# A change to a kernel

A Trainium2 kernel in raw Bass. Each change is traced through the code before it is run; then its result is given, and at the end why.

## The inputs

From the reference program:

~~~python
D_MODEL = 1024
BATCH = 1
SEQ = 512
DEPTH = 2
N_MIXERS = 2
ROPE_THETA = 500000.0
RMS_EPS = 1e-6
Q_BLOCK = 128
MLA_HEADS = 16
MLA_NOPE = 128
MLA_ROPE = 64
MLA_V = 128
MLA_QK = MLA_NOPE + MLA_ROPE
MLA_Q_LORA = 384
MLA_KV_LORA = 256
MLA_IN = MLA_Q_LORA + MLA_KV_LORA + MLA_ROPE + MLA_HEADS * MLA_V
NSA_HEADS = 16
NSA_GROUPS = 4
NSA_HPG = NSA_HEADS // NSA_GROUPS
NSA_DK = 96
NSA_DV = 64
NSA_ROT = NSA_DK // 4
CMP_LEN = 32
CMP_STRIDE = 16
SEL_LEN = 64
N_SELECT = 16
WINDOW = 512
NSA_Q_BLOCK = 64
SEL_FORCE = 1e4
NSA_SIZES = (NSA_HEADS * NSA_DK,
             NSA_GROUPS * NSA_DK, NSA_GROUPS * NSA_DV,
             NSA_GROUPS * NSA_DK, NSA_GROUPS * NSA_DV,
             NSA_GROUPS * NSA_DK, NSA_GROUPS * NSA_DV,
             3 * NSA_HEADS, NSA_HEADS * NSA_DV)
NSA_IN = sum(NSA_SIZES)
kernel_name = "hybrid_mla_nsa_gated_trunk"
_drawn_inputs = setup_inputs
def setup_inputs(seed: int = 0) -> dict:
    key = jax.random.key(seed)
    k = jax.random.split(key, 24)
    n_mla = (DEPTH + N_MIXERS - 1) // N_MIXERS
    n_nsa = (DEPTH + N_MIXERS - 2) // N_MIXERS
    def dense(kk, shape):
        return jax.random.normal(kk, shape, jnp.float32) * shape[-2] ** -0.5
    def gain(kk, shape):
        return 1.0 + 0.05 * jax.random.normal(kk, shape, jnp.float32)
    x = jax.random.normal(k[0], (BATCH, SEQ, D_MODEL), jnp.float32)
    offsets = jax.random.randint(k[1], (BATCH, 1), 0, 1024, dtype=jnp.int32)
    positions = offsets + jnp.arange(SEQ, dtype=jnp.int32)[None, :]
    return {
        "x": x,
        "positions": positions,
        "norm_g": gain(k[2], (DEPTH, D_MODEL)),
        "mla_w_in": dense(k[3], (n_mla, D_MODEL, MLA_IN)),
        "mla_g_cq": gain(k[4], (n_mla, MLA_Q_LORA)),
        "mla_w_uq": dense(k[5], (n_mla, MLA_Q_LORA, MLA_HEADS * MLA_QK)),
        "mla_g_ckv": gain(k[6], (n_mla, MLA_KV_LORA)),
        "mla_w_ukv": dense(k[7], (n_mla, MLA_KV_LORA, MLA_HEADS * (MLA_NOPE + MLA_V))),
        "mla_g_q": gain(k[8], (n_mla, MLA_QK)),
        "mla_g_k": gain(k[9], (n_mla, MLA_QK)),
        "mla_w_out": dense(k[10], (n_mla, MLA_HEADS * MLA_V, D_MODEL)),
        "nsa_w_in": dense(k[11], (n_nsa, D_MODEL, NSA_IN)),
        "nsa_g_q": gain(k[12], (n_nsa, NSA_DK)),
        "nsa_g_k": gain(k[13], (n_nsa, 3, NSA_DK)),
        "nsa_pe_k": 0.02 * jax.random.normal(k[14], (n_nsa, CMP_LEN, NSA_DK), jnp.float32),
        "nsa_w1_k": dense(k[15], (n_nsa, CMP_LEN * NSA_DK, NSA_DK)),
        "nsa_w2_k": dense(k[16], (n_nsa, NSA_DK, NSA_DK)),
        "nsa_pe_v": 0.02 * jax.random.normal(k[17], (n_nsa, CMP_LEN, NSA_DV), jnp.float32),
        "nsa_w1_v": dense(k[18], (n_nsa, CMP_LEN * NSA_DV, NSA_DV)),
        "nsa_w2_v": dense(k[19], (n_nsa, NSA_DV, NSA_DV)),
        "nsa_w_out": dense(k[20], (n_nsa, NSA_HEADS * NSA_DV, D_MODEL)),
    }
def setup_inputs(seed=0):
    import zlib
    import numpy as np
    out = dict(_drawn_inputs(seed))
    spreads = {}
    factors = {'norm_g': 3.798,
     'mla_g_cq': 8.0,
     'mla_g_ckv': 7.961,
     'mla_g_q': 8.0,
     'mla_g_k': 8.0,
     'nsa_g_q': 8.0,
     'nsa_g_k': 8.0,
     'nsa_pe_k': 8.0,
     'nsa_pe_v': 64.0}
    for name, (base, spread) in spreads.items():
        noise = np.random.default_rng([zlib.crc32(name.encode()), seed]).standard_normal(out[name].shape)
        drawn = base * np.exp(spread * noise) if base else spread * noise
        out[name] = __import__('jax').numpy.asarray(drawn.astype(out[name].dtype))
    for name, factor in factors.items():
        out[name] = (out[name] * factor).astype(out[name].dtype)
    return out
~~~

## The kernel

This version passes the check below. Parts that the changes do not touch are left out, as marked.

~~~python
from contextlib import ExitStack
import numpy as np
import concourse.bass as bass
from concourse import mybir
F32 = mybir.dt.float32
F32R = mybir.dt.float32r
BF16 = mybir.dt.bfloat16
I32 = mybir.dt.int32
ACT = mybir.ActivationFunctionType
ALU = mybir.AluOpType
AX = mybir.AxisListType
P = 128
# ... lines 13 to 21 left out
QK = NOPE + ROPE
# ... lines 23 to 30 left out
G, HPG, DK, DV = 4, 4, 96, 64
# ... lines 32 to 39 left out
CVW = G * (DK + DV)
DV1 = DV + 1
KS, VS, KW, VW = 0, G * DK, G * (DK + DV1), G * (2 * DK + DV1)
# ... lines 43 to 46 left out
KP = 4
CW = 512
# ... lines 49 to 55 left out
        self.eng, self.sem, self.n, self.base = eng, sem, 0, 0
# ... lines 57 to 70 left out
def trunk(nc, x, positions, inv_freq, norm_g, mla_w_in, mla_g_cq, mla_w_uq, mla_g_ckv, mla_w_ukv,
          mla_g_q, mla_g_k, mla_w_out, nsa_w_in, nsa_g_q, nsa_g_k, nsa_pe_k, nsa_w1_k, nsa_w2_k,
          nsa_pe_v, nsa_w1_v, nsa_w2_v, nsa_w_out, out):
    with ExitStack() as whole:
        names = set()
        def sem(name):
            assert name not in names
            names.add(name)
            return whole.enter_context(nc.semaphore(name))
# ... lines 80 to 97 left out
        w_raw = [keep(f"w_raw{s}", [P, KP, CW]) for s in range(2)]
        w_hi = [keep(f"w_hi{s}", [P, KP, CW], F32R) for s in range(2)]
        w_lo = [keep(f"w_lo{s}", [P, KP, CW], F32R) for s in range(2)]
# ... lines 101 to 120 left out
        with ExitStack() as layer:
            z_sb = at_slab("z_sb", 0, [P, NT, ZZ])
            with ExitStack() as ctx:
# ... lines 124 to 212 left out
                at_raw = lambda r, c: w_raw[r][:, :, c * HALF:(c + 1) * HALF]
# ... lines 214 to 218 left out
                h_half = lambda k, t: (h_hi[:, k * KP:(k + 1) * KP, t * HALF:(t + 1) * HALF],
                                       h_lo[:, k * KP:(k + 1) * KP, t * HALF:(t + 1) * HALF])
# ... lines 221 to 252 left out
                for b, c0 in ((1, KS), (2, KW)):
                    for t in range(NT):
                        item.append((kvr[:, t, c0:c0 + G * DK], gk1[:, b, :], t, G))
                item.append((kcmp[:, :], gk1[:, 0, :], NT, 1))
                for g in range(G):
# ... lines 258 to 264 stand in the diff
                small_in, w1k_in, w1v_in, spread = sem("small_in"), sem("w1k_in"), sem("w1v_in"), sem("spread")
                pe_turned, pe_copied, kc_turned, kc_copied, vc_turned, vc_copied = (sem(n) for n in (
                    "pe_turned", "pe_copied", "kc_turned", "kc_copied", "vc_turned", "vc_copied"))
                hidk_done, hidv_done, bias_copied, hidden, cmp_done, cmp_out, cleared = (sem(n) for n in (
                    "hidk_done", "hidv_done", "bias_copied", "hidden", "cmp_done", "cmp_out", "cleared"))
# ... lines 270 to 272 left out
                    "kt_turned", "kt_hi", "kt_lo", "gate_act", "pool_m"))
                OUT_PIECES, OUT_J = 8, 4
                KV_CHUNKS, KV_W = 4, (2 * CVW + CVW + GW) // 4
                mid = [(mla_w_out[0], j * KP, c * CW, CW) for c in range(2) for j in range(OUT_J)]
                in_cols = ([(QW + c * KV_W, KV_W) for c in range(KV_CHUNKS)] + [(c * CW, CW) for c in range(QW // CW)]
# ... lines 278 to 283 stand in the diff
                    tile_of = [(0, (0, 1)), (1, (0, 1)), (2, (0,)), (2, (1,)), (3, (0,)), (3, (1,))]
                    left_of = lambda j: SEQ - j * P
                    at_of, cols = {}, 0
                    for j, branches in block_of:
# ... lines 288 to 324 left out
                    def sync(sp):
                        rows = nsa_w_out[0].rearrange("(k p) c -> p k c", p=P)
                        for g in range(2, 2 * OC):
                            sp.wait_ge(w_lo_made, g - 1)
                            k0, c0 = g % 2 * KP, g // 2 * CW
                            sp.dma_start(w_raw[g % 2][:, :, :], rows[:, k0:k0 + KP, c0:c0 + CW]).then_inc(w_landed[g % 2], 16)
# ... lines 331 to 336 left out
                    def tensor(pe):
# ... lines 338 to 397 left out
                        def start_scores(n):
                            pe.wait_ge(q_lo, n + 1)
                            if n == 0:
                                pe.wait_ge(n_left, NT * NIN)
# ... lines 402 to 433 left out
                        def values(n, i):
# ... lines 435 to 440 left out
                            for b in range(2):
                                c0 = (VS, VW)[b] + n // HPG * DV1
# ... lines 443 to 461 left out
                        def out_products():
                            for c in range(OC):
                                for j in range(2):
                                    pe.wait_ge(w_lo_made, 2 * c + j + 1)
                                    for t in range(NT):
# ... lines 467 to 471 left out
                                        for k in range(KP):
                                            if c == 0 and t == 0:
                                                pe.wait_ge(o1_lo_made, j * KP + k + 1)
# ... lines 475 to 526 left out
                    def scalar(act):
                        def high(n):
                            act.wait_ge(q_turned, n + 1)
                            nc.scalar.activation(qT_hi[n % 2][0:DK, :], x_bank[0:DK, :], ACT.Copy).then_inc(q_hi, 1)
# ... lines 531 to 538 left out
                        def max_row(n):
                            act.wait_ge(m_turned, n + 1)
                            nc.scalar.activation(qT_hi[n % 2][DK:DK + 2, :], x_bank[0:2, :], ACT.Copy,
                                                 scale=-1.0).then_inc(m_in, 1)
                        def w_high(g):
# ... lines 544 to 546 left out
                            nc.scalar.activation(w_hi[g % 2][:, :, :], w_raw[g % 2][:, :, :], ACT.Copy).then_inc(w_hi_made, 1)
                        def o_high(k):
                            act.wait_ge(o1_turned, k + 1)
                            nc.scalar.activation(o_hi[k][:, :], turn_bank[k % 2][:, :], ACT.Copy).then_inc(o1_hi_made, 1)
# ... lines 551 to 573 left out
                    def gpsimd(pool):
                        o = Order(pool, pool_s)
                        def w_low(g):
                            pool.wait_ge(w_hi_made, g + 1)
                            nc.gpsimd.tensor_tensor(w_lo[g % 2][:, :, :], w_raw[g % 2][:, :, :],
                                                    w_hi[g % 2][:, :, :].bitcast(F32), ALU.subtract).then_inc(w_lo_made, 1)
                        pool.wait_ge(n_left, NT * NIN)
# ... lines 581 to 591 left out
                    def vector(dve):
                        o = Order(dve, dve_s)
                        def low(n):
                            dve.wait_ge(q_hi, n + 1)
                            nc.vector.tensor_tensor(qT_lo[n % 2][:, :], x_bank[0:DK, :], qT_hi[n % 2][0:DK, :].bitcast(F32),
                                                    ALU.subtract).then_inc(q_lo, 1)
# ... lines 598 to 609 left out
                        def compressed_max(n):
# ... lines 611 to 613 left out
                            nc.vector.tensor_tensor(c_s[:, :, :], two[:, :, 1, :], c_s[:, :, :], ALU.add).then_inc(c_left, 1)
# ... lines 615 to 617 left out
                            nc.vector.tensor_tensor(c_s[:, :, :], c_s[:, :, :],
                                                    c_max[:, :].unsqueeze(2).to_broadcast([P, NT, NC]),
                                                    ALU.subtract).then_inc(c_shift, 1)
# ... lines 621 to 651 left out
                        def o_low(k):
                            dve.wait_ge(o1_hi_made, k + 1)
                            nc.vector.tensor_tensor(o_lo[k][:, :], turn_bank[k % 2][:, :], o_hi[k][:, :].bitcast(F32),
                                                    ALU.subtract).then_inc(o1_lo_made, 1)
# ... lines 656 to 688 left out
                        for c in range(OC):
                            for t in range(NT):
                                dve.wait_ge(out_done, NT * (2 * c + 1) + t + 1)
                                at = x_sb[:, t, c * CW:(c + 1) * CW]
                                nc.vector.tensor_tensor(at, out_bank(c, t)[:, :], at, ALU.add).then_inc(out_left, 1)
# ... lines 694 to 697 left out
                def _(sp):
# ... lines 699 to 704 left out
                    def piece(g):
                        c0, width = chunks[g // 2]
# ... lines 707 to 712 left out
                        sp.dma_start(w_raw[g % 2][:, :, 0:width],
                                     w_rows[:, g % 2 * KP:(g % 2 + 1) * KP, c0:c0 + width]
# ... lines 715 to 750 left out
                    free_raw(0, NZ - 1)
                    load_kv(0)
                    load_q(0)
                    free_raw(1, NZ - 1)
# ... lines 755 to 761 stand in the diff
                        if g == 1:
# ... lines 763 to 772 stand in the diff
                            load_kv(k_weights(s))
                        if (q_weights(s) or 0) > 1:
                            load_q(q_weights(s))
                    for g in range(1, NM):
                        mid_piece(g)
                        if g == OUT_PIECES + 2:
                            sp.wait_ge(m_done, NT * OUT_PIECES)
# ... lines 780 to 782 left out
                            sp.dma_start(w1k[:, :, :], nsa_w1_k[0].rearrange("(l d) e -> d l e", d=DK)).then_inc(w1k_in, 16)
                            sp.dma_start(w1v[:, :, :], nsa_w1_v[0].rearrange("(l d) e -> d l e", d=DV)).then_inc(w1v_in, 16)
                        if g == OUT_PIECES + 14:
                            sp.wait_ge(cmp_out, 1)
                            sp.wait_ge(cleared, 2)
# ... lines 788 to 794 stand in the diff
                def slots(step, first=KV0):
                    for s in range(first, SLOTS0 + 2):
                        step(s)
                @block.tensor
                def _(pe):
# ... lines 800 to 811 left out
                    def product(n, t, kt):
                        width = chunks[n][1]
                        tok, k, s = slice(t * P, (t + 1) * P), kt % KP, kt // KP
                        return mm3(nc, bank[t][:, 0:width], (h_hi[:, kt, tok], h_lo[:, kt, tok]),
                                   (w_hi[s][:, k, 0:width], w_lo[s][:, k, 0:width]),
                                   start=kt == 0, stop=kt == 2 * KP - 1)
# ... lines 818 to 827 left out
                    for k in range(KP):
# ... lines 829 to 835 left out
                    for t in range(NT):
                        for k in range(KP, 2 * KP):
# ... lines 838 to 841 left out
                    for j in range(2):
                        pe.wait_ge(a_lo, 2 + j)
                        for t in range(NT):
                            if j == 0:
                                pe.wait_ge(c_left, t + 1)
                            for k in range(KP):
# ... lines 848 to 986 left out
                    def turn_x1(k):
                        if k % 4 == 0:
                            pe.wait_ge(x1_left, NT * (k // 4 + 1))
# ... lines 990 to 995 left out
                    def mid_product(g, t, k, high, low):
                        w, k0, c0, width = mid[g]
                        kt, tok = k0 + k, slice(t * P, (t + 1) * P)
                        return mm3(nc, bank[t][:, 0:width], (high[:, kt, tok], low[:, kt, tok]),
                                   (w_hi[g % 2][:, k, 0:width], w_lo[g % 2][:, k, 0:width]),
# ... lines 1001 to 1007 stand in the diff
                                for t in range(NT):
                                    if kt == 0 and t == NT - 1:
                                        pe.wait_ge(o_free, 4 * H + 1)
                                    last = mid_product(g, t, k, o_hi, o_lo)
                                    if k == KP - 1:
                                        last.then_inc(m_done, 1)
# ... lines 1014 to 1020 stand in the diff
                                for k in range(KP):
                                    last = mid_product(g, t, k, o_hi, o_lo)
                                last.then_inc(m_done, 1)
                                if g == OUT_J + 1:
# ... lines 1025 to 1030 left out
                    def turn_c(c0, width, g, b, done):
                        for t in range(NT):
                            last = nc.tensor.transpose(bank[b][0:width, t * P:(t + 1) * P],
                                                       kcvc[:, t, c0 + g * width:c0 + (g + 1) * width], ident[:, :])
                        last.then_inc(done, 1)
                    def turn_kc(g):
                        if g == 0:
                            pe.wait_ge(n_left, NT)
                            pe.wait_ge(pe_copied, 1)
                        turn_c(KC, DK, g, 4 + g, kc_turned)
                    def turn_vc(g):
                        if g == 0:
                            pe.wait_ge(n_left, 2 * NT)
# ... lines 1044 to 1072 left out
                    def turn_k(b, g):
# ... lines 1074 to 1078 left out
                        c0 = (KS, KW)[b]
                        for t in range(NT):
                            last = nc.tensor.transpose(bank[4 + g][0:DK, t * P:(t + 1) * P],
                                                       kvr[:, t, c0 + g * DK:c0 + (g + 1) * DK], ident[:, :])
# ... lines 1083 to 1099 left out
                        beside[(2, part // 4, part % 4)] = (
                            lambda part=part, vc=vc: [hidden_k(part)] + ([turn_vc(vc)] if vc is not None else []))
                        beside[(3, part // 4, part % 4)] = lambda part=part: hidden_v(part)
                    def in_products():
# ... lines 1104 to 1110 stand in the diff
                                    elif j == 0:
                                        pe.wait_ge(n_left, NT * (c - 1) + t + 1)
                                    for k in range(KP):
                                        if c == 0 and t == 0:
                                            pe.wait_ge(h1_lo_made, j * KP + k + 1)
                                        last = mid_product(g, t, k, h1_hi, h1_lo)
                                    last.then_inc(m_done, 1)
# ... lines 1118 to 1134 left out
                def _(act):
# ... lines 1136 to 1142 left out
                    nc.scalar.activation(warm[:, :], ident[:, :], ACT.Copy)
                    def hi(g):
# ... lines 1145 to 1149 left out
                        width = chunks[g // 2][1]
                        nc.scalar.activation(w_hi[g % 2][:, :, 0:width], w_raw[g % 2][:, :, 0:width],
                                             ACT.Copy).then_inc(a_hi, 1)
                    def sum_hi(n):
                        act.wait_ge(s_made, n + 1)
                        if n < 3:
                            nc.scalar.activation(h_sum[n][0][:, :, :], h_part[n][:, :, :], ACT.Copy).then_inc(s_hi, 1)
                        else:
                            act.wait_ge(a_done, NT * NCC)
                            nc.scalar.activation(h_half(0, 1)[0], h_sum4[:, :, :], ACT.Copy).then_inc(s_hi, 1)
                    def block_hi(i):
# ... lines 1161 to 1175 left out
                        nc.scalar.activation(in_ring(w_hi, i), w_block[b], ACT.Copy).then_inc(z_hi, 1)
                    def z_copy(q):
                        act.wait_ge(z_used, 7 * q + 1)
                        nc.scalar.activation(z_at(q, 0, 0), two(z_bank(7 * q)), ACT.Copy).then_inc(z_copied, 1)
# ... lines 1180 to 1194 left out
                    def c_square(t):
                        act.wait_ge(c_left, NT + t + 1)
                        for s, (c0, width) in enumerate(((0, CQ), (CQ, CKV))):
                            nc.scalar.activation(junk_c[:, 0:width], c_sb[:, t, c0:c0 + width], ACT.Square,
                                                 scale=float(width) ** -0.5, accum_out=ms_c[:, t, s:s + 1]
                                                 ).then_inc(c_squared, 1)
                            act.wait_ge(c_squared, 3 * t + s + 1)
                        nc.scalar.activation(junk_c[:, 0:ROPE], c_sb[:, t, CQ + CKV:CC], ACT.Square,
                                             scale=float(QK) ** -0.5, accum_out=kpe_ms[:, t, 1:2]).then_inc(c_squared, 1)
                        act.wait_ge(c_squared, 3 * t + 3)
                    def c_scale(t):
                        if t == 0:
                            act.wait_ge(c_factor, 1)
                        for s, (c0, width) in enumerate(((0, CQ), (CQ, CKV))):
                            last = nc.scalar.activation(c_sb[:, t, c0:c0 + width], c_sb[:, t, c0:c0 + width], ACT.Copy,
                                                        scale=ms_c[:, t, s:s + 1])
# ... lines 1211 to 1234 left out
                    def split_q(p):
# ... lines 1236 to 1240 left out
                        nc.scalar.activation(wh_hi[p % 2][:, 0:KQ * WQ], wh_raw[p > 0][:, 0:KQ * WQ], ACT.Copy).then_inc(wq_hi_made, 1)
                    def split_kv(n):
# ... lines 1243 to 1247 left out
                        nc.scalar.activation(wh_hi[n % 2][:, KQ * WQ:], wh_raw[n > 0][:, KQ * WQ:], ACT.Copy).then_inc(wk_hi_made, 1)
                    def q_stats(m):
# ... lines 1250 to 1252 left out
                        for c in range(2):
                            last = nc.scalar.activation(sq_junk[:, c * QK:(c + 1) * QK], q_of(m)[:, c * QK:(c + 1) * QK], ACT.Square,
                                                        scale=float(QK) ** -0.5, accum_out=ms_q[:, m % NT, c:c + 1])
                        last.then_inc(q_squares, 1)
                    def kv_stats(m):
# ... lines 1258 to 1262 left out
                        nc.scalar.activation(sq_junk[:, 2 * QK:], kv_of(m)[:, 0:NOPE], ACT.Square,
                                             scale=float(QK) ** -0.5, accum_out=ms_k[:, m % NT:m % NT + 1]).then_inc(k_squares, 1)
                        nc.scalar.activation(kv_sb[:, m % (4 * NT), :], kv_of(m)[:, 0:WKV], ACT.Copy).then_inc(kv_out, 1)
                    def high(m):
                        act.wait_ge(x_done, m + 1)
                        t = m % NT
                        nc.scalar.activation(qkT_hi[m // NT % 2][:, :, t * P:(t + 1) * P],
                                             x_bank[m % 2][:, :].rearrange("p (a t) -> p a t", a=4),
                                             ACT.Copy).then_inc(x_hi, 1)
                    def exponential(s):
# ... lines 1273 to 1275 left out
                        nc.scalar.activation(prob[:, i % 2, 0:keys], below[i % 2][:, 0:keys], ACT.Exp, scale=-1.0,
                                             bias=negmax[:, a, i:i + 1], accum_out=rowsum[:, a, i:i + 1]
                                             ).then_inc(exp_done, 1)
                    def probs_out(s):
                        act.wait_ge(t_done, s + 1)
                        i = s % NT
                        nc.scalar.activation(probT[:, i % 2, 0:(i + 1) * P], pt_bank[:, 0:(i + 1) * P],
                                             ACT.Copy).then_inc(pt_ready, 1)
# ... lines 1284 to 1302 left out
                    def mid_high(g):
                        act.wait_ge(m_landed[g % 2], 16 * (g // 2 + 1))
                        if g < 2:
                            act.wait_ge(kv_done, NT * (H - 1 + g))
                            act.wait_ge(q_done, NT * (H // 2 - 1 + g))
# ... lines 1308 to 1313 stand in the diff
                        act.wait_ge(o_turned, k + 1)
                        nc.scalar.activation(o_hi[:, k, :], bank[4 + k % 4][:, :], ACT.Copy).then_inc(o_hi_made, 1)
                    def x1_high(k):
                        act.wait_ge(x1_turned, k + 1)
                        nc.scalar.activation(h1_hi[:, k, :], bank[4 + k % 4][:, :], ACT.Copy,
                                             scale=g_x[1][:, k:k + 1]).then_inc(h1_hi_made, 1)
                    def x1_square(t):
                        act.wait_ge(x1_left, NT + t + 1)
                        nc.scalar.activation(junk_x1[:, :], x_sb[:, t, :], ACT.Square, scale=float(DM) ** -0.5,
                                             accum_out=ms_r[:, t:t + 1]).then_inc(x1_squared, 1)
                        act.wait_ge(x1_squared, t + 1)
                    def leave(c, t):
                        act.wait_ge(m_done, NT * (OUT_PIECES + 2 * c + 1) + t + 1)
                        width, r = in_cols[c][1], ms_r[:, t:t + 1]
# ... lines 1328 to 1331 left out
                        k0, k1 = 2 * KV_W - CVW, 3 * KV_W - CVW
                        s_end, w_start = G * DK - k0, G * (DK + DV) - k0
                        w_end = G * (2 * DK + DV) - k1
                        parts = {0: [flat(kcvc, 0, 0, KV_W)],
                                 1: [flat(kcvc, KV_W, 0, CVW - KV_W), flat(kvr, 0, CVW - KV_W, KV_W)],
                                 2: [flat(kvr, k0, 0, s_end), spaced(VS, s_end), flat(kvr, KW, w_start, KV_W)],
# ... lines 1338 to 1343 left out
                        for dst, acc in parts[c]:
                            last = nc.scalar.activation(dst, acc, ACT.Silu if c >= 7 else ACT.Copy, scale=r)
                        last.then_inc(n_left, 1)
                    def square1(n):
                        if n >= 3:
                            act.wait_ge(averaged1, n - 2)
                        act.wait_ge(n_left, NT * (3 if n < 4 else 4 if n <= KCMP else 5 if n < 13 else 6 if n < 17 else 7))
# ... lines 1351 to 1360 left out
                    def k_high(u):
                        act.wait_ge(kt_turned, u + 1)
                        nc.scalar.activation(kT_hi[0:DK, u // G, u % G, :], bank[4 + u % G][0:DK, :], ACT.Copy).then_inc(kt_hi, 1)
                    def middle():
# ... lines 1365 to 1394 left out
                        for s in range(2 * NIN):
# ... lines 1396 to 1398 left out
                            if s == 2 * NIN - 1:
                                first_high()
                                act.wait_ge(w_landed[0], 16)
                                act.wait_ge(m_done, NT * (NM - 1))
                                nc.scalar.activation(w_hi[0][:, :, :], w_raw[0][:, :, :], ACT.Copy).then_inc(w_hi_made, 1)
# ... lines 1404 to 1413 left out
                    def tanh():
                        act.wait_ge(n_left, 4 * NT)
                        nc.scalar.activation(gates, gates, ACT.Tanh, scale=0.5).then_inc(gate_act, 1)
                    def kc_high():
                        act.wait_ge(kt_turned, 2 * G + 1)
                        nc.scalar.activation(kcT[:, 0, :, :], bank[4][0:DK, 0:P].rearrange("p (g n) -> p g n", g=G),
                                             ACT.Copy).then_inc(kt_hi, 1)
                    for p in range(NB + 1):
# ... lines 1422 to 1440 left out
                        if 15 <= p < 15 + KQ + KKV:
                            k = p - 15
                            act.wait_ge(c_turned, k + 1)
                            nc.scalar.activation(c_hi[:, k, :], bank[4 + k % 4][:, :], ACT.Copy,
                                                 scale=g_c[:, k:k + 1]).then_inc(c_hi_made, 1)
# ... lines 1446 to 1450 left out
                def _(pool):
# ... lines 1452 to 1468 left out
                    def lo(g):
                        pool.wait_ge(a_hi, g + 1)
                        width = chunks[g // 2][1]
                        nc.gpsimd.tensor_tensor(w_lo[g % 2][:, :, 0:width], w_raw[g % 2][:, :, 0:width],
                                                w_hi[g % 2][:, :, 0:width].bitcast(F32), ALU.subtract).then_inc(a_lo, 1)
                    lo(1)
                    pool.wait_ge(x_squared, NT)
                    oa.link(nc.gpsimd.tensor_scalar(ms_x[:, :], ms_x[:, :], EPS, None, ALU.add))
                    nc.gpsimd.tensor_tensor(ms_x[:, :], ms_x[:, :], minus_half[:, 0:NT], ALU.pow).then_inc(r_made, 1)
                    pool.wait_ge(c_squared, 3 * NT)
                    oa.link(nc.gpsimd.tensor_scalar(ms_c[:, :, :], ms_c[:, :, :], EPS, None, ALU.add))
# ... lines 1480 to 1484 left out
                    def q_factor(m):
                        pool.wait_ge(q_squares, m + 1)
                        at = ms_q[:, m % NT, :]
                        o.link(nc.gpsimd.tensor_tensor(at, at, kpe_ms[:, m % NT, 0:1].to_broadcast([P, 2]), ALU.add))
                        nc.gpsimd.tensor_tensor(at, at, minus_half[:, 0:2], ALU.pow).then_inc(q_factors, 1)
                    def k_factor(m):
# ... lines 1491 to 1493 left out
                        o.link(nc.gpsimd.tensor_tensor(at, at, kpe_ms[:, t, 1:2], ALU.add))
# ... lines 1495 to 1499 left out
                    def rotate(m):
# ... lines 1501 to 1512 left out
                        nc.gpsimd.tensor_tensor(both(0), twice(0), twice(1), ALU.subtract)
                        nc.gpsimd.tensor_tensor(both(HALF0), twice(2), twice(3), ALU.add).then_inc(q_rotated, 1)
# ... lines 1515 to 1518 left out
                        if (q_tile(s - 1) or 0) >= NT:
                            rotate(q_tile(s - 1))
                        if q_tile(s) is not None:
                            q_factor(q_tile(s))
# ... lines 1523 to 1532 stand in the diff
                        om.link(nc.gpsimd.tensor_scalar(m, m, 1.0 / DK, EPS, ALU.mult, ALU.add))
                        nc.gpsimd.tensor_tensor(m, m, minus_half[:, 0:item[n][3]], ALU.pow).then_inc(factor1, 1)
                    for g in range(OUT_PIECES + 2):
                        mid_low(g)
                    pool.wait_ge(x1_squared, NT)
                    om.link(nc.gpsimd.tensor_scalar(ms_r[:, :], ms_r[:, :], EPS, None, ALU.add))
                    nc.gpsimd.tensor_tensor(ms_r[:, :], ms_r[:, :], minus_half[:, 0:NT], ALU.pow).then_inc(r1_made, 1)
                    pool.wait_ge(m_done, NT * OUT_PIECES)
# ... lines 1541 to 1543 left out
                    for c0 in (VS, VW):
                        om.link(nc.gpsimd.memset(
                            kvr[:, :, c0:c0 + G * DV1].rearrange("p t (g d) -> p t g d", g=G)[:, :, :, DV:DV1], 1.0))
# ... lines 1547 to 1557 left out
                    nc.gpsimd.tensor_tensor(w_lo[0][:, :, :], w_raw[0][:, :, :], w_hi[0][:, :, :].bitcast(F32),
                                            ALU.subtract).then_inc(w_lo_made, 1)
                    sparse_gpsimd(pool)
                @block.vector
                def _(dve):
# ... lines 1563 to 1566 left out
                    nc.vector.tensor_tensor(w_lo[0][:, :, 0:CC // 2], w_raw[0][:, :, 0:CC // 2],
                                            w_hi[0][:, :, 0:CC // 2].bitcast(F32), ALU.subtract).then_inc(a_lo0, 1)
                    dve.wait_ge(g_copied, 1)
                    for k in range(DM // P):
                        dve.wait_ge(h_hi_made, k + 1)
                        nc.vector.scalar_tensor_tensor(h_lo[:, k, :], bank[k][:, :], g_x[0][:, k:k + 1],
                                                       h_hi[:, k, :].bitcast(F32), ALU.mult,
                                                       ALU.subtract).then_inc(h_lo_made, 1)
# ... lines 1575 to 1580 left out
                    oa.link(nc.vector.tensor_scalar(turns[:, :], ang[:, :], 1 / TWO_PI, ROUND, ALU.mult, ALU.add))
                    oa.link(nc.vector.tensor_scalar(turns[:, :], turns[:, :], -ROUND, None, ALU.add))
                    oa.link(nc.vector.scalar_tensor_tensor(ang[:, :], turns[:, :], -C1, ang[:, :], ALU.mult, ALU.add))
                    oa.link(nc.vector.scalar_tensor_tensor(ang[:, :], turns[:, :], -C2, ang[:, :], ALU.mult, ALU.add))
                    oa.link(nc.vector.scalar_tensor_tensor(ang[:, :], turns[:, :], -C3, ang[:, :], ALU.mult, ALU.add))
# ... lines 1586 to 1588 left out
                    nc.vector.tensor_scalar(quarter[:, :], quarter[:, :], -1.0, float(np.pi / 2), ALU.mult,
                                            ALU.add).then_inc(table_ready, 1)
# ... lines 1591 to 1595 left out
                    def lo(g):
                        dve.wait_ge(a_hi, g + 1)
                        width = chunks[g // 2][1]
                        nc.vector.tensor_tensor(w_lo[g % 2][:, :, 0:width], w_raw[g % 2][:, :, 0:width],
                                                w_hi[g % 2][:, :, 0:width].bitcast(F32), ALU.subtract).then_inc(a_lo, 1)
                    def c_leave(n, t):
                        c0, width = chunks[n]
# ... lines 1603 to 1614 left out
                    def sum_lo(n):
                        dve.wait_ge(s_hi, n + 1)
                        if n < 3:
                            nc.vector.tensor_tensor(h_sum[n][1][:, :, :], h_part[n][:, :, :],
                                                    h_sum[n][0][:, :, :].bitcast(F32), ALU.subtract).then_inc(s_lo, 1)
                        else:
                            nc.vector.tensor_tensor(h_half(0, 1)[1], h_sum4[:, :, :], h_half(0, 1)[0].bitcast(F32),
                                                    ALU.subtract).then_inc(s_lo, 1)
                    def h_sums():
                        s1, s2, s3 = (h_part[n][:, :, :] for n in range(3))
                        oz.link(whole(s3, 0, 1))
                        by_gain(s1, 1, s3, ALU.add).then_inc(s_made, 1)
                        oz.link(whole(w_diff[:, :, :], 0, 0))
                        dve.wait_ge(s_made, 1)
                        nc.vector.tensor_tensor(s2, s1, w_diff[:, :, :], ALU.subtract).then_inc(s_made, 1)
                        nc.vector.tensor_tensor(s3, w_diff[:, :, :], s3, ALU.subtract).then_inc(s_made, 1)
                        dve.wait_ge(s_made, 3)
                        by_gain(h_sum4, 0, s2, ALU.subtract).then_inc(s_made, 1)
                        dve.wait_ge(s_made, 4)
                    def block_lo(i):
# ... lines 1635 to 1637 left out
                        nc.vector.tensor_tensor(in_ring(w_lo, i), w_block[i % 7], in_ring(w_hi, i).bitcast(F32),
                                                ALU.subtract).then_inc(z_lo, 1)
                    def w_difference(i):
# ... lines 1641 to 1651 left out
                        nc.vector.tensor_tensor(w_block[b], minuend, subtrahend, ALU.subtract).then_inc(t_made, 1)
                    def z_sums(p):
# ... lines 1654 to 1658 left out
                        if b == 2:
                            dve.wait_ge(z_copied, q + 1)
                            nc.vector.tensor_tensor(z21, acc, z11, ALU.add).then_inc(z_sum, 1)
                            done(1)
                            nc.vector.tensor_tensor(z12, two(z_bank(p - 1)), z21, ALU.add).then_inc(z_sum, 1)
                        if b == 3:
                            done(2)
                            nc.vector.tensor_tensor(z22, acc, z12, ALU.add).then_inc(z_sum, 1)
                            nc.vector.tensor_tensor(z21, acc, z21, ALU.add).then_inc(z_sum, 1)
                        if b == 4:
                            nc.vector.tensor_tensor(z11, acc, z11, ALU.add).then_inc(z_sum, 1)
                        if b == 5:
                            done(3)
                            nc.vector.tensor_tensor(z12, acc, z12, ALU.add).then_inc(z_sum, 1)
                        if b == 6:
                            done(4)
                            nc.vector.tensor_tensor(z21, acc, z21, ALU.add).then_inc(z_sum, 1)
# ... lines 1676 to 1711 left out
                    def c_low(k):
                        dve.wait_ge(c_hi_made, k + 1)
                        nc.vector.scalar_tensor_tensor(c_lo[:, k, :], bank[4 + k % 4][:, :], g_c[:, k:k + 1],
                                                       c_hi[:, k, :].bitcast(F32), ALU.mult,
                                                       ALU.subtract).then_inc(c_lo_made, 1)
                    o = Order(dve, dve_sem)
                    def split_q(p):
                        dve.wait_ge(wq_hi_made, p + 1)
                        nc.vector.tensor_tensor(wh_lo[p % 2][:, 0:KQ * WQ], wh_raw[p > 0][:, 0:KQ * WQ],
                                                wh_hi[p % 2][:, 0:KQ * WQ].bitcast(F32), ALU.subtract).then_inc(wq_ready, 1)
                    def split_kv(n):
                        dve.wait_ge(wk_hi_made, n + 1)
                        nc.vector.tensor_tensor(wh_lo[n % 2][:, KQ * WQ:], wh_raw[n > 0][:, KQ * WQ:],
                                                wh_hi[n % 2][:, KQ * WQ:].bitcast(F32), ALU.subtract).then_inc(wk_ready, 1)
# ... lines 1726 to 1731 left out
                    def rotate(m):
# ... lines 1733 to 1744 left out
                        nc.vector.tensor_tensor(both(HALF0), twice(2), twice(3), ALU.add).then_inc(q_rotated, 1)
# ... lines 1746 to 1752 left out
                    def low(m):
# ... lines 1754 to 1761 left out
                        nc.vector.tensor_tensor(lo[0:ROPE, 2, at], src[0:ROPE, 3 * P:4 * P], hi[0:ROPE, 3, at].bitcast(F32),
                                                ALU.subtract).then_inc(x_free, 1)
# ... lines 1764 to 1824 left out
                    def x1_leave(c):
                        for t in range(NT):
                            dve.wait_ge(m_done, NT * (OUT_J * c + OUT_J - 1) + t + 1)
                            at = x_sb[:, t, c * CW:(c + 1) * CW]
                            nc.vector.tensor_tensor(at, bank[t][:, :], at, ALU.add).then_inc(x1_left, 1)
                    def x1_low(k):
                        dve.wait_ge(h1_hi_made, k + 1)
                        nc.vector.scalar_tensor_tensor(h1_lo[:, k, :], bank[4 + k % 4][:, :], g_x[1][:, k:k + 1],
                                                       h1_hi[:, k, :].bitcast(F32), ALU.mult,
                                                       ALU.subtract).then_inc(h1_lo_made, 1)
                    for k in range(ZZ // P):
                        dve.wait_ge(o_hi_made, k + 1)
                        nc.vector.tensor_tensor(o_lo[:, k, :], bank[4 + k % 4][:, :], o_hi[:, k, :].bitcast(F32),
                                                ALU.subtract).then_inc(o_lo_made, 1)
# ... lines 1839 to 1864 left out
                    def k_low(u):
                        dve.wait_ge(kt_hi, u + 1)
                        nc.vector.tensor_tensor(kT_lo[:, u // G, u % G, :], bank[4 + u % G][0:DK, :],
                                                kT_hi[0:DK, u // G, u % G, :].bitcast(F32), ALU.subtract).then_inc(kt_lo, 1)
                    def kc_low():
                        dve.wait_ge(kt_hi, 2 * G + 1)
                        nc.vector.tensor_tensor(kcT[:, 1, :, :], bank[4][0:DK, 0:P].rearrange("p (g n) -> p g n", g=G),
                                                kcT[:, 0, :, :].bitcast(F32), ALU.subtract).then_inc(kt_lo, 1)
# ... lines 1873 to 1943 left out
~~~

## The check

Each version is built for the chip and then run in the instruction-level simulator with its race detector on. The run must end, and the outputs must be finite and agree with the reference within bounds. A version can fail by a data race, a semaphore race, a deadlock, NaN or inf, wrong values, a read of memory that it has not written, or a refusal by the build. The simulator fills memory that was never written with NaN and refuses most reads of bytes that still belong to an earlier tile.

## Change 1, to the kernel above

~~~diff
--- before.py
+++ after.py
@@ -258,7 +258,8 @@
                     for t in range(NT):
                         item.append((qs[:, t, g * G * DK:(g + 1) * G * DK], gq1[:, :], t, G))
                 m_landed = [sem(f"m_landed{b}") for b in range(2)]
-                m_hi, m_lo, m_done, x1_left, n_left = (sem(n) for n in ("m_hi", "m_lo", "m_done", "x1_left", "n_left"))
+                m_hi, m_negated, m_done, x1_left, n_left = (sem(n) for n in ("m_hi", "m_negated", "m_done", "x1_left", "n_left"))
+                m_added = [sem(f"m_added{b}") for b in range(2)]
                 o_turned, o_hi_made, o_lo_made = sem("o_turned"), sem("o_hi_made"), sem("o_lo_made")
                 x1_turned, h1_hi_made, h1_lo_made, x1_squared, r1_made = (sem(n) for n in (
                     "x1_turned", "h1_hi_made", "h1_lo_made", "x1_squared", "r1_made"))
@@ -278,6 +279,9 @@
                            + [(QW + KV_CHUNKS * KV_W + c * CW, CW) for c in range(Z1 // CW)])
                 mid += [(nsa_w_in[0], j * KP, c0, width) for c0, width in in_cols for j in range(2)]
                 NM, NIN = len(mid), len(in_cols)
+                def mid_rows(g):
+                    w, k0, c0, width = mid[g]
+                    return w.rearrange("(k p) c -> p k c", p=P)[:, k0:k0 + KP, c0:c0 + width]
                 def sparse_attention():
                     U = 6
                     block_of = [(0, (0,)), (0, (1,)), (1, (0,)), (1, (1,)), (2, (0, 1)), (3, (0, 1))]
@@ -755,7 +759,7 @@
                     load_kv(1)
                     load_q(1)
                     def mid_piece(g):
-                        w, k0, c0, width = mid[g]
+                        width = mid[g][3]
                         if g == 0:
                             sp.wait_ge(wq_ready, 1)
                             sp.wait_ge(wk_ready, 1)
@@ -763,10 +767,8 @@
                             sp.wait_ge(wq_ready, H // 2)
                             sp.wait_ge(wk_ready, H)
                         if g >= 2:
-                            sp.wait_ge(m_lo, g - 1)
-                        sp.dma_start(w_raw[g % 2][:, :, 0:width],
-                                     w.rearrange("(k p) c -> p k c", p=P)[:, k0:k0 + KP, c0:c0 + width]
-                                     ).then_inc(m_landed[g % 2], 16)
+                            sp.wait_ge(m_hi, g - 1)
+                        sp.dma_start(w_raw[g % 2][:, :, 0:width], mid_rows(g)).then_inc(m_landed[g % 2], 16)
                     mid_piece(0)
                     for s in range(KV0, SLOTS0):
                         if (k_weights(s) or 0) > 1:
@@ -788,7 +790,7 @@
                             for i in range(NT):
                                 sp.dma_start(v_diag[i * NC:(i + 1) * NC, :, i, :], vcmp[:, :, :]).then_inc(spread, 16)
                     for j, src in enumerate(first_pieces(nsa_w_out[0], 0, CW)):
-                        sp.wait_ge(m_lo, NM - 1 + j)
+                        sp.wait_ge(m_hi, NM - 1 + j)
                         sp.dma_start(w_raw[j][:, :, :], src).then_inc(w_landed[j], 16)
                     sp.wait_ge(spread, 16 * NT)
                     sparse_sync(sp)
@@ -1001,7 +1003,7 @@
                                    start=kt == 0, stop=kt == w.shape[0] // P - 1)
                     def out_products():
                         for g in range(OUT_J):
-                            pe.wait_ge(m_lo, g + 1)
+                            pe.wait_ge(m_added[g % 2], 16 * (g // 2 + 1))
                             for k in range(KP):
                                 kt = g * KP + k
                                 pe.wait_ge(o_lo_made, kt + 1)
@@ -1014,7 +1016,7 @@
                                 if kt + 4 < ZZ // P:
                                     turn_o(kt + 4)
                         for g in range(OUT_J, OUT_PIECES):
-                            pe.wait_ge(m_lo, g + 1)
+                            pe.wait_ge(m_added[g % 2], 16 * (g // 2 + 1))
                             for t in range(NT):
                                 if g == OUT_J:
                                     pe.wait_ge(x1_left, t + 1)
@@ -1104,7 +1106,7 @@
                         for c in range(NIN):
                             for j in range(2):
                                 g = OUT_PIECES + 2 * c + j
-                                pe.wait_ge(m_lo, g + 1)
+                                pe.wait_ge(m_added[g % 2], 16 * (g // 2 + 1))
                                 for t in range(NT):
                                     if j == 0 and c == 0:
                                         pe.wait_ge(x1_left, NT + t + 1)
@@ -1308,6 +1310,8 @@
                         else:
                             act.wait_ge(m_done, NT * (g - 1))
                         width = mid[g][3]
+                        nc.scalar.activation(w_lo[g % 2][:, :, 0:width], w_raw[g % 2][:, :, 0:width],
+                                             ACT.Copy, scale=-1.0).then_inc(m_negated, 1)
                         nc.scalar.activation(w_hi[g % 2][:, :, 0:width], w_raw[g % 2][:, :, 0:width],
                                              ACT.Copy).then_inc(m_hi, 1)
                     def o_high(k):
@@ -1523,10 +1527,9 @@
                     slots(step)
                     om = Order(pool, pool_m)
                     def mid_low(g):
-                        pool.wait_ge(m_hi, g + 1)
-                        width = mid[g][3]
-                        nc.gpsimd.tensor_tensor(w_lo[g % 2][:, :, 0:width], w_raw[g % 2][:, :, 0:width],
-                                                w_hi[g % 2][:, :, 0:width].bitcast(F32), ALU.subtract).then_inc(m_lo, 1)
+                        pool.wait_ge(m_negated, g + 1)
+                        nc.gpsimd.dma_start(w_lo[g % 2][:, :, 0:mid[g][3]], mid_rows(g), accum_op=ALU.add
+                                            ).then_inc(m_added[g % 2], 16)
                     def factor_item(n):
                         pool.wait_ge(averaged1, n + 1)
                         m = mean[:, n, 0:item[n][3]]
~~~

### Trace

1. The hunks, in order.
 - Semaphores: `m_lo` goes; `m_negated` and a pair `m_added[0..1]` come.
 - `mid_rows(g)`: a new helper giving the DRAM view of piece g.
 - `mid_piece`: the reload of `w_raw[g % 2]` waits on `m_hi` instead of `m_lo`.
 - The first `nsa_w_out` pieces: the same swap, `m_hi >= NM - 1 + j`.
 - PE, three places (`out_products` twice, `in_products`): `m_lo >= g + 1` becomes `m_added[g % 2] >= 16 * (g // 2 + 1)`.
 - ACT `mid_high`: a new activation writes `w_lo[g % 2]` with scale -1 before the one that writes `w_hi[g % 2]`.
 - Pool `mid_low`: the subtract becomes an accumulating DMA from DRAM onto `w_lo[g % 2]`.

2. Arithmetic. The old value was `w_raw - w_hi`. The new one is `ACT.Copy` with `scale=-1.0` into F32R, which gives -round(w) = -hi if the rounding is symmetric in sign, and then `accum_op=ALU.add` of w, giving w - hi. The sign is right. `mid_rows(g)` unpacks the same `w, k0, c0, width`, and the destination has the same shape, [128, 4, width]. The values agree with the old ones.

3. Is the DMA legal? It is issued as `nc.gpsimd.dma_start`. The Trainium skill's DMA page ties both accumulate and cast to SWDGE, and says a float32r destination always casts. Both conditions point to gpsimd, which is used. A piece of 128 x 4 rows gives 512 runs, about 32 per engine, so the count is small. The skill does not say whether cast and accumulate combine in one DMA; a build refusal stays possible but is not shown by the lines.

4. Reload of `w_raw`. For g = 2, SP waits `m_hi >= 1`, the completion of the second activation of piece 0. The readers of `w_raw[0]` are the negation and the hi copy, both on ACT, whose queue the skill calls strict FIFO; hi comes second. Pool no longer reads `w_raw` in these pieces, because its source is DRAM. For the tail, j = 0 waits `m_hi >= NM - 1`, so piece NM-2 (slot 0) is finished; j = 1 waits `m_hi >= NM`. Slot reuse is covered.

5. Overwriting `w_lo`. For g >= 2, ACT first waits `m_done >= NT * (g - 1)`: at g = 2 that is 4, so all four tiles of piece 0 have been multiplied and `w_lo[0]` is free. For g < 2 the waits on `kv_done` and `q_done` stand ahead of both activations. The negation is therefore ordered after the PE reads wherever the hi write is.

6. DMA against negation. Pool waits `m_negated >= g + 1`, raised by the instruction that writes `w_lo`, so the read-modify-write finds the finished negation. The next write of the slot is the negation of g+2, after `m_done` of g, which follows PE's wait on `m_added`. That also keeps two DMAs on one `m_added[b]` from being in flight together: piece 0 raises it to 16, and piece 2 is issued only after PE has used 16. The thresholds are 16, 16, 32, 32 for g = 0, 1, 2, 3; for g = 9 it is 16 * 5 = 80 on slot 1, whose fifth piece is 9. The counts hold.

7. Who orders PE's read of `w_hi`? `mid_product` passes `(w_hi[g % 2][:, k, 0:width], w_lo[g % 2][:, k, 0:width])`, so PE reads both. Formerly the chain was hi copy, `m_hi`, Pool subtract, `m_lo`, PE; one wait covered both buffers. Now the chain is negation, `m_negated`, DMA, `m_added`, PE. On ACT the order is negation of g (`.then_inc(m_negated, 1)`), then hi copy of g (`.then_inc(m_hi, 1)`). The increment that releases the DMA comes from the instruction before the hi copy, so `m_added` says nothing about the hi copy of the same piece. In the printed lines `m_hi` is waited on only by SP, for `w_raw`.

8. Can another PE wait close it? For g = 0..3 there is `pe.wait_ge(o_lo_made, kt + 1)`, which goes back to `o_high` on ACT; its place relative to `mid_high` is in lines left out. For g = 4, `x1_left` comes from DVE after `m_done` of older pieces. For g = 5 the printed lines give only `m_added[1] >= 48`, then four tiles of products. In `in_products`, `n_left` is waited on only at `j == 0`, and `h1_lo_made` only at `c == 0`. For c = 1, j = 1, which is g = 11, the only new wait is `m_added[1] >= 96`. For the last piece, j = 1 again, it is the same before its first tile.

9. Does an indirect path exist for g = 11? The negation of 11 follows the hi copy of 10 in ACT order, so `m_added` for 11 implies that the hi copy of 10 is done, and no more. The SP chain on `m_hi` leads to `m_landed`, which only ACT reads, for a later piece. Pool's DMA does not look at `m_hi`. No edge leads from the hi copy of 11 to PE's products of 11.

10. Time does not supply the missing order. The hi copy of 2048 elements takes around 1.9 us by the ScalarE page's formula, and a 1 MiB DMA takes several microseconds, so the copy would usually land first. That is timing, not ordering; the hi write and the matmul read of `w_hi[1]` remain unordered, and a detector working on semaphore order reports it.

11. Other places. The drop of Pool's `m_hi` wait is the removal that matters. No cycle appears: ACT waits on `m_done` of g-2, Pool on ACT, PE on the DMA, SP on ACT. `w_lo` is written in full width by the negation before the DMA reads it, so no unwritten bytes are read.

12. Forecast. The build question of step 3 is only possible, while the unordered pair in steps 7 to 9 is present on every schedule, at g = 5 and at j = 1 pieces such as g = 11. The expected first failure is a data race on `w_hi` between the ACT hi copy and the PE products.

Verdict before the run: it fails with a data race (chance of passing: 7 in 100).

### Result

The version failed with a data race.

~~~text
RaceCondition: Single-core race (core 0)
READ(w_hi0) without proper synchronization with prior op WRITE(w_hi0) which is Activation instruction #533, but this READ is only synchronized with Activation instructions through #532.
Prior Instruction I-8364 : ACT Activation out=[dt.float32r@w_hi0_set:[[2048, 128], [1, 2048]]] in=[dt.float32@w_raw0_set:[[2048, 128], [1, 2048]], 0, 1, 0] func=ActivationFunctionType.Copy  update:S[m_hi]++1
Current Instruction I-3998 :  PE Matmult wait:S[x1_left]>=1 out=[dt.float32@bank0_set:[[512, 128], [1, 512]]] in=[dt.float32r@w_hi0_set:[[2048, 128], [1, 512]], dt.float32r@o_hi_108_set:[[8192, 128], [1, 128]]] start_tensor_calc=True stop_tensor_calc=False tile_size=(128, 128) tile_position=(0, 0) 
~~~

## Trying a fix

Step 7 found this. The read waiting `x1_left>=1` is g = 4, t = 0, before step 12's g = 5; #533 is its hi copy, #532 its negation. Pool must wait for `m_hi`: that follows the negation on ACT, so one line covers both writes at all three PE places.

~~~diff
--- before.py
+++ after.py
@@ -1528,5 +1528,5 @@
                     om = Order(pool, pool_m)
                     def mid_low(g):
-                        pool.wait_ge(m_negated, g + 1)
+                        pool.wait_ge(m_hi, g + 1)
                         nc.gpsimd.dma_start(w_lo[g % 2][:, :, 0:mid[g][3]], mid_rows(g), accum_op=ALU.add
                                             ).then_inc(m_added[g % 2], 16)
~~~

With `m_hi >= g + 1` ahead of the DMA, `m_added` carries both ACT writes of piece g to PE, for every g. ACT raises `m_hi` without waiting on Pool for that piece, so no cycle or count changes; `m_negated` merely stays unwaited. The remaining risk is hidden behind the race: the accumulating DMA casts to F32R, and rounding the source before the add would lose the low part. That keeps some doubt. Chance of passing: 82 in 100.

The patched version passed the check.

The run confirms that waiting on `m_hi` ends the race, and that casting with accumulation stays within the check's bounds; the patched version was not run on a chip. It cures the fault but orders more than needed: the DMA never touches `w_hi`, so its overlap with the hi copy is given up, and `m_negated` stays unwaited. "Pool must wait" is too strong: PE could wait before its reads.

## Why change 1 failed

For each buffer that a reader uses and another engine writes, some wait that it meets must be ordered after the last write of that buffer. Before the change Pool's `m_hi` wait, passed on through `m_lo`, did that.

On a chip the engines synchronise only through semaphores, by the Trainium skill's architecture page, so stale `w_hi` is possible. By its figures a copy takes about 1.9 us against about 6 us for a 1 MiB DMA, so it would usually land first; not run.

The trace in hindsight. The forecast was right, and step 7 decided it; it holds, and the report shows it for piece 4. Step 9's claim that no edge exists for piece 11, and with it step 12's claim for the j = 1 pieces, rests on left-out lines: PE waits on `n_left` at piece 10, ACT raises `n_left` in `leave`, and the order of `leave` against `mid_high` is not printed. Recounted: `16 * (g // 2 + 1)` gives 48 at piece 5, 80 at 9 and 96 at 11; 128 x 4 runs over 16 engines is 32; 186 + 0.833 x 2048 is about 1892 ns. Step 12 listed piece 5 and the j = 1 pieces; the report came at piece 4, which step 8 had examined without calling it open. Step 3's doubt about cast with accumulate is settled for the build and simulator: the failing version was built and run as far as the race, and the patched version passed. Step 8's order of `o_high` against `mid_high` rested on left-out lines.

To carry over. When one wait that covered two buffers is moved to an earlier increment, check for each buffer the consumer still reads whether the new semaphore, or another wait that the consumer meets, is ordered after its last write; a second write on the same queue after the earlier increment is not covered by that increment.
